# A change to a kernel

A Trainium2 kernel in raw Bass. Each change is traced through the code before it is run; then its result is given, and at the end why.

## The inputs

From the reference program:

~~~python
D_MODEL = 1024
BATCH = 1
SEQ = 512
DEPTH = 1
HEAD_DIM = 64
NSA_HEADS = 8
NSA_GROUPS = 2
NSA_REP = NSA_HEADS // NSA_GROUPS
CMP_BLOCK = 32
CMP_STRIDE = 16
CMP_HIDDEN = 256
SEL_BLOCK = 64
SEL_TOPK = 16
NSA_WINDOW = 512
NSA_QBLOCK = 128
SWA_HEADS = 8
SWA_KV_HEADS = 2
SWA_REP = SWA_HEADS // SWA_KV_HEADS
SWA_WINDOW = 128
SWA_QBLOCK = 128
D_FF = 4 * D_MODEL
NUM_BUCKETS = 32
MAX_DISTANCE = 1024
N_BIAS_HEADS = NSA_HEADS + SWA_HEADS
RMS_EPS = 1e-6
NSA_Q_DIM = NSA_HEADS * HEAD_DIM
NSA_KV_DIM = NSA_GROUPS * HEAD_DIM
SWA_Q_DIM = SWA_HEADS * HEAD_DIM
SWA_KV_DIM = SWA_KV_HEADS * HEAD_DIM
IN_SIZES = (NSA_Q_DIM,) + (NSA_KV_DIM,) * 6 + (3 * NSA_HEADS, SWA_Q_DIM, SWA_KV_DIM, SWA_KV_DIM, D_MODEL, D_MODEL)
IN_DIM = int(sum(IN_SIZES))
IN_OFFSETS = tuple(int(o) for o in np.cumsum(IN_SIZES)[:-1])
DEPTH_2 = 2
GRID_W = 64
CTX_LEN = 256
A_HEADS = D_MODEL // (2 * HEAD_DIM)
A_WIDTH = A_HEADS * 2 * HEAD_DIM
A_IN_WIDTH = 4 * A_WIDTH
B_KV_HEADS = 4
def setup_inputs(seed=0):
    out = dict(first_inputs(seed))
    for name, value in second_inputs(seed + 1).items():
        if name != "x":
            out[name + "_2"] = value
    return out
def setup_inputs(seed=0):
    import zlib
    import numpy as np
    out = dict(_drawn_inputs(seed))
    spreads = {}
    factors = {'attn_sinks': 8.0,
     'b_mod_2': 7.546,
     'norm_g_2': 7.92,
     'a_lambda_q1_2': 8.0,
     'a_lambda_k1_2': 200.0,
     'a_lambda_q2_2': 3.334,
     'a_lambda_k2_2': 2.982,
     'a_subln_g_2': 8.0,
     'b_sink_2': 8.0,
     'final_g_2': 20.784}
    for name, (base, spread) in spreads.items():
        noise = np.random.default_rng([zlib.crc32(name.encode()), seed]).standard_normal(out[name].shape)
        drawn = base * np.exp(spread * noise) if base else spread * noise
        out[name] = jnp.asarray(drawn.astype(out[name].dtype))
    for name, factor in factors.items():
        out[name] = (out[name] * factor).astype(out[name].dtype)
    return out
~~~

## The kernel

This version passes the check below. Parts that the changes do not touch are left out, as marked.

~~~python
from contextlib import ExitStack
import concourse.bass as bass
from concourse import mybir
F32 = mybir.dt.float32
F32R = mybir.dt.float32r
ALU = mybir.AluOpType
ACT = mybir.ActivationFunctionType
AX = mybir.AxisListType
P = 128
D = 1024
KT = D // P
S = 512
C = 256
SC = S + C
QT = S // P
HD = 64
REP = 4
NCMP = 31
HID = 256
EPS = 1e-6
# ... lines 21 to 25 left out
MRAW = 4
# ... lines 27 to 32 left out
N_G = 16
N_UP = 8
N_OUT = 8
N_MLP = 64
N_MOD = 48
# ... lines 38 to 41 left out
U_UP = U_G + N_G
U_OUT = U_UP + N_UP
U_MLP = U_OUT + N_OUT
U_A = U_MLP + N_MLP
# ... lines 46 to 49 left out
U_END = U_BO + N_OUT
ATT_ORDER = [0, 1, 10, 11, 12, 2, 13, 3, 14, 4, 15, 5, 16, 6, 17, 7, 18, 8, 23, 9, 24, 19, 20, 21, 22]
U_TURN = 22
U_CPRE = [ATT_ORDER.index(5) + 1, ATT_ORDER.index(9) + 1]
# ... lines 54 to 60 stand in the diff
    KB = 1024
    with ExitStack() as ctx:
        def at(name, kb, shape, dt=F32):
            return nc.alloc_sbuf_tensor_at(name, shape, dt, offset=base + int(kb * KB))
        def sem(name):
            return ctx.enter_context(nc.semaphore(name))
# ... lines 67 to 69 left out
        x1h = at("x1h", 32, [P, KT, S], F32R)
        x1l = at("x1l", 48, [P, KT, S], F32R)
        x2h = at("x2h", 32, [P, KT, SC], F32R)
        x2l = at("x2l", 56, [P, KT, SC], F32R)
        hc = at("hc", 80, [P, KT, SC])
        c0 = 104
        ident = at("ident", c0, [P, P])
        ones = at("ones", c0 + 0.5, [P, P])
        small = at("small", c0 + 1, [P, 896])
        rstd = at("rstd", c0 + 4.5, [P, SC])
        sq = at("sq", c0 + 7.5, [P, 2, SC])
        sqsum = at("sqsum", c0 + 13.5, [P, SC])
# ... lines 82 to 146 left out
        tg_parts = [at("tg0", 64, [P, 4, 2, S]), at("tg1", z + 32, [P, 2, 2, S]), at("tg2", z + 72, [P, 2, 2, S])]
        tg = [tg_parts[0][:, m] if m < 4 else tg_parts[m // 2 - 1][:, m % 2] for m in range(8)]
        g_stage = at("g_stage", z + 80, [P, 3, S])
        f_t = at("f_t", z + 32, [P, KT, S])
# ... lines 151 to 154 left out
        mraw = at("mraw", z + 70, [P, MRAW, KT, P])
        crow = at("crow", z + 56, [P, 2, D])
# ... lines 157 to 163 stand in the diff
        o2 = at("o2", z, [P, KT, SC])
        a_q = [at("a_q0", z + 48, [P, SC]), at("a_q1", z + 24, [P, SC])]
# ... lines 166 to 171 left out
        cos_t = at("cos_t", z + 57, [P, S])
        sin_t = at("sin_t", z + 59, [P, S])
# ... lines 174 to 191 left out
        ps = ctx.enter_context(nc.psum_tensor("ps", [P, 8, 512], F32))
        cps = ps[:, 4:8].rearrange("p (v b) c -> p v (b c)", v=2)
        def pair(n):
            return ps[:, 2 * n:2 * n + 2].rearrange("p b c -> p (b c)")
        dbias = nc.dram_tensor("dbias", [16, 8, TBL], F32, kind="Internal").ap()
        half = KT // 2
        gates = nc.dram_tensor("gates", [8, P, 2, S], F32, kind="Internal").ap()
# ... lines 199 to 215 left out
        tab_in = sem("tab_in")
        ctx_in = sem("ctx_in")
# ... lines 218 to 224 stand in the diff
        def begin_after(eng, name):
            eng.wait_ge(phase_end, 3 * (PHASES.index(name) + 1))
        class Own:
            n = 0
        def done(ins):
            Own.n += 1
            ins.then_inc(v_self, 1)
        def settle(v):
            v.wait_ge(v_self, Own.n)
# ... lines 234 to 238 left out
        def split_high(act, u, i=None, step=0):
            if u >= U_END and i is None:
                return
            v = lambda c: c if i is None else i * step + c
            assert step % RAW == 0
            act.wait_ge(raw_in[u % RAW], 16 * (u // RAW + 1) if i is None else i * (16 * step // RAW) + 16 * (u // RAW + 1))
            if u < N_ATT + 1:
                if u >= SPL_ATT:
                    act.wait_ge(unit, u - SPL_ATT + 1)
            else:
                act.wait_ge(unit, v(u - SPL + 1))
            nc.scalar.activation(split(u)[0], raw[:, u % RAW], ACT.Copy).then_inc(w_hi, 1)
        def load_unit(sp, u, src, i=None, step=0):
# ... lines 252 to 256 left out
        def products(u, parts, k0=0, k1=KT, first=True, last=True):
            for k in range(k0, k1):
                for wi, w in enumerate(split(u)):
                    for o, xh, xl in parts:
                        mm = nc.tensor.matmul(o, w[:, k], xh(k), start=(first and k == k0 and wi == 0),
                                              stop=(last and k == k1 - 1 and wi == 1))
                    if wi == 0:
                        for o, xh, xl in parts:
                            mm = nc.tensor.matmul(o, w[:, k], xl(k), start=False, stop=False)
            return mm
# ... lines 267 to 270 left out
        def unit_done(eng, u, i=None, step=0):
            eng.wait_ge(unit, u + 1 if i is None else i * step + (u + 1))
        NORM_SEMS = ["src", "sq", "add", "mm", "ln", "r", "t", "hi", "lo"]
        class Norm:
            sems = {n: sem("norm_" + n) for n in NORM_SEMS}
            ends = dict.fromkeys(NORM_SEMS, 0)
            def __init__(self, **counts):
                self.base = dict(Norm.ends)
                for n in NORM_SEMS:
                    Norm.ends[n] += counts.get(n, 1 if n in ("mm", "ln", "r") else 8)
                self.src, self.sq, self.add, self.mm, self.ln, self.r, self.t, self.hi, self.lo = \
                    [Norm.sems[n] for n in NORM_SEMS]
            def wait(self, eng, name, count):
                eng.wait_ge(Norm.sems[name], self.base[name] + count)
        def square_tile(act, nm, k, src, n):
            if k >= 2:
                nm.wait(act, "add", k - 1)
            nc.scalar.activation(sq[:, k % 2, 0:n], src, ACT.Square).then_inc(nm.sq, 1)
# ... lines 289 to 295 left out
        def sum_features(pe, nm, n, bank, added=KT):
            nm.wait(pe, "add", added)
            mm = nc.tensor.matmul(ps[:, bank, 0:min(n, S)], ones[:], sqsum[:, 0:min(n, S)], start=True, stop=True)
            if n > S:
                mm = nc.tensor.matmul(ps[:, bank + 1, 0:n - S], ones[:], sqsum[:, S:n], start=True, stop=True)
            mm.then_inc(nm.mm, 1)
        def make_rstd(act, nm, n, bank):
            nm.wait(act, "mm", 1)
            src = ps[:, bank:bank + 2].rearrange("p b c -> p (b c)")[:, 0:n]
            nc.scalar.activation(rstd[:, 0:n], src, ACT.Ln, bias=eps_t[:], scale=1.0 / D).then_inc(nm.ln, 1)
            nm.wait(act, "ln", 1)
# ... lines 307 to 313 stand in the diff
        nm3b = Norm(add=0, mm=0)
        nm4 = Norm(src=0, add=4)
        nm4c = Norm(src=0, sq=0, add=0, mm=0, ln=0, r=0)
        sq_odd = sem("sq_odd")
        nm5 = Norm(src=0, hi=0, lo=0)
        n3_sum = sem("n3_sum")
        cvec = sem("cvec")
        epsh_ok = sem("epsh_ok")
# ... lines 322 to 327 left out
        gel_t = sem("gel_t")
        pr_mm = sem("pr_mm")
# ... lines 330 to 336 stand in the diff
        g_out = [sem(f"g_out{i}") for i in range(3)]
        gate_in = [sem(f"gate_in{i}") for i in range(2)]
        up_y = sem("up_y")
        up_hi = sem("up_hi")
        wo_free = [sem(f"wo_free{i}") for i in range(3)]
        wo_f = [sem(f"wo_f{i}") for i in range(3)]
# ... lines 343 to 346 left out
        ml_f = sem("ml_f")
        mod_in = [sem(f"mod_in{i}") for i in range(MRAW)]
        mod_mul = sem("mod_mul")
        crow_in = sem("crow_in")
        c_tanh = sem("c_tanh")
# ... lines 352 to 385 left out
        def attn_scores(pe, A, n, heads=range(REP)):
# ... lines 387 to 607 left out
        def steps2():
            out = []
            for kt in range(2):
                for i in range(QT):
# ... lines 612 to 616 left out
                    for rp in range(2):
                        out.append(dict(q=lambda j, qs=qs, kt=kt, rp=rp: b_q[halves(j % 2), kt * REP + 2 * rp + j // 2, qs],
# ... lines 619 to 625 left out
                                        first=True, end=True, last=(rp == 1),
# ... lines 627 to 630 left out
        A1 = Attn("at1", steps1(), 4, 512, sb1, pt1, 3, dict(act=fin1_act, dve=fin1_dve))
        A2 = Attn("at2", steps2(), 2, 1024, b_sb, b_pt, 3, dict(act=fin2_act, dve=fin2_dve))
        A2.k2 = sem("at2_hi")
        def gate_tiles(pe, x):
            for y in (2 * x, 2 * x + 1):
# ... lines 636 to 641 left out
                mm = products(u, [(ps[:, 5], lambda k: x1h[:, k, :], lambda k: x1l[:, k, :])], k, k + 1,
                              first=(k == 0), last=(k == KT - 1))
# ... lines 644 to 659 left out
        A1.tb = 1
        A1.between_pe, A1.between_act = gate_tiles, gate_out
# ... lines 662 to 664 left out
        def _(sp):
# ... lines 666 to 686 left out
            for u in range(RAW, N_ATT):
# ... lines 688 to 693 left out
                if RAW + 3 <= u < RAW + 19:
# ... lines 695 to 697 left out
                    sp.dma_start(strip_s[a:a + 8], bass.AP(dbias.tensor, 8 * 8 * TBL + 383 - a,
# ... lines 699 to 701 left out
            with sp.Fori(0, 3) as i:
                for j in range(4):
# ... lines 704 to 714 stand in the diff
                load_unit(sp, U_UP + j, t["w_up"][j])
            sp.dma_start(hc[:, :, 0:S], t["xT"]).then_inc(x_in[0], 16)
            sp.dma_start(hc[:, :, S:SC], t["ctxT"]).then_inc(ctx_in, 16)
            with sp.Fori(0, 2) as i:
                for j in range(4):
                    load_unit(sp, U_OUT + j, t["w_out"][bass.ds(i * 4 + j, 1)].rearrange("o p k m -> p (o k) m"), i, 4)
# ... lines 721 to 769 left out
        def _(pe):
# ... lines 771 to 789 left out
            for u in range(N_ATT):
                src = ATT_ORDER[u]
                split_ready(pe, u)
                if not IS_CMP[u]:
# ... lines 794 to 796 left out
                    if u == 0:
                        for k in range(KT):
                            nm1.wait(pe, "lo", k + 1)
                            mm = products(u, [(ps[:, 0], lambda k: x1h[:, k, :], lambda k: x1l[:, k, :])], k, k + 1,
                                          first=(k == 0), last=(k == KT - 1))
# ... lines 802 to 835 left out
            end_phase(pe, "prep")
            begin_after(pe, "prep")
# ... lines 838 to 844 stand in the diff
                if m >= 2:
                    pe.wait_ge(up_free, m - 1)
                split_ready(pe, U_UP + m)
                products(U_UP + m, [(ps[:, b], lambda k: o1h[:, k, :], lambda k: o1l[:, k, :])], 0, 4)
                products(U_UP + m, [(ps[:, b + 1], lambda k: o1h[:, k, :], lambda k: o1l[:, k, :])], 4, 8).then_inc(unit, 1)
            def staggered(pe, u0, tile_ready, parts):
                for k in range(KT + LAG):
                    for n in range(2):
                        c = k - n * LAG
                        if not 0 <= c < KT:
                            continue
                        if c == 0:
                            split_ready(pe, u0 + n)
                        if n == 0:
                            tile_ready(c)
                        mm = products(u0 + n, parts(n), c, c + 1, first=(c == 0), last=(c == KT - 1))
                        if c == KT - 1:
                            mm.then_inc(unit, 1)
            def out_products(n, u0, yh, yl, wide):
                with pe.Fori(0, 2) as i:
                    for j in range(4):
# ... lines 866 to 877 left out
                        else:
                            products(u0 + j, parts).then_inc(unit, 1)
            def y_parts(j):
                return [(ps[:, 6 + j % 2], lambda k: y1h[:, k, :], lambda k: y1l[:, k, :])]
            staggered(pe, U_OUT, lambda k: pe.wait_ge(up_free, k + 1), y_parts)
            for j in range(2, N_OUT):
# ... lines 884 to 904 stand in the diff
                            pe.wait_ge(ml_lo, i * 8 + 7)
                            products(u, [(ps[:, j % 4], lambda k: m_h[:, k, :], lambda k: m_l[:, k, :])], 0, 7, last=False)
                            pe.wait_ge(ml_lo, i * 8 + 8)
                            mm = products(u, [(ps[:, j % 4], lambda k: m_h[:, k, :], lambda k: m_l[:, k, :])], 7, 8, first=False)
# ... lines 909 to 920 stand in the diff
            nm3a.wait(pe, "add", KT - 1)
            nc.tensor.matmul(ps[:, 4], ones[:], sqsum[:, 0:S], start=True, stop=False)
            nm3a.wait(pe, "sq", KT)
            nc.tensor.matmul(ps[:, 4], ones[:], sq[:, 1, 0:S], start=False, stop=True).then_inc(nm3a.mm, 1)
            def first_ctx(j):
                split_ready(pe, U_A + j)
                return products(U_A + j, [(ps[:, 2 * j + 1, 0:C], lambda k: x2h[:, k, S:SC], lambda k: x2l[:, k, S:SC])])
            def first_x(j, k):
                return products(U_A + j, [(ps[:, 2 * j], lambda k: x2h[:, k, 0:S], lambda k: x2l[:, k, 0:S])], k, k + 1,
                                first=(k == 0), last=(k == KT - 1))
# ... lines 931 to 938 left out
            for k in range(KT + LAG):
                if k < KT:
                    nm3b.wait(pe, "lo", k + 1)
                    mm = first_x(0, k)
                    if k == KT - 1:
                        mm.then_inc(unit, 1)
# ... lines 945 to 951 stand in the diff
                    j, k = divmod(x, KT)
                    u = U_A + 4 * c + j
                    if k == 0:
                        split_ready(pe, u, i, 8)
                        if i is not None or c:
# ... lines 957 to 1009 left out
            def attend(head, more):
# ... lines 1011 to 1073 left out
                if not more:
                    dense(7)
                    assert pos[0] == N_OUT * (KT - 1)
            project((None, 0), 2 * KT, 2 * KT)
            all_heads(pe, attend)
            end_phase(pe, "heads")
# ... lines 1080 to 1086 stand in the diff
                    parts.append((ps[:, 2 * (u % 2) + 1, 0:C], lambda k: x2h[:, k, S:SC], lambda k: x2l[:, k, S:SC]))
                return parts
            staggered(pe, U_B, lambda k: nm4.wait(pe, "lo", k + 1), b_parts)
# ... lines 1090 to 1111 left out
        def _(act):
            for h in range(4):
                hs = slice(2 * h, 2 * h + 2)
# ... lines 1115 to 1128 left out
            for u in range(N_ATT):
# ... lines 1130 to 1136 left out
                if u in (0, 1):
                    act.wait_ge(raw_ev, u + 1)
                    for g in range(2):
                        for op in range(2):
                            src = vT[g * HD:(g + 1) * HD, u].rearrange("p (t o) -> p t o", o=2)[:, :, op]
# ... lines 1142 to 1148 left out
                if u == U_TURN - 1:
                    act.wait_ge(gel_t, 1)
                    nc.scalar.activation(gl2[:], gl1[:], ACT.Tanh, scale=GELU_C).then_inc(th_a, 1)
            split_high(act, N_ATT + 1)
            end_phase(act, "prep")
            begin_after(act, "prep")
            act.wait_ge(strips_in, 512)
# ... lines 1156 to 1163 stand in the diff
                act.wait_ge(up_y, m + 1)
# ... lines 1165 to 1179 stand in the diff
                act.dma_start(mraw[:, c], t["w_mod"][c].rearrange("p (k m) -> p k m", k=KT)).then_inc(mod_in[c], 16)
# ... lines 1181 to 1197 stand in the diff
                        nm3c.wait(act, "mm", 1)
                        nc.scalar.activation(rstd[:, S:SC], ps[:, 5, 0:C], ACT.Ln, bias=eps_t[:], scale=1.0 / D).then_inc(nm3c.ln, 1)
                        nm3c.wait(act, "ln", 1)
                        nc.scalar.activation(rstd[:, S:SC], rstd[:, S:SC], ACT.Exp, scale=-0.5).then_inc(nm3c.r, 1)
                    if last and k >= 0:
                        nm3c.wait(act, "t", k + 1)
                        shift_tile(k, 0, xn3, 1).then_inc(nm3c.hi, 1)
                    unit_done(act, U_MLP + j, i, 16)
                    if last and k == KT - 1:
                        act.wait_ge(ml_f, 4 + N_MLP)
                        square_tile(act, nm3a, k, f_t[:, k, :], S)
                    split_high(act, U_MLP + j + 2, i, 16)
                    if last and 0 <= k < KT - 1:
                        act.wait_ge(ml_f, 4 + N_MLP - KT + k + 1)
                        square_tile(act, nm3a, k, f_t[:, k, :], S)
                    if j < 8:
# ... lines 1214 to 1219 stand in the diff
                        act.dma_start(mraw[:, c % MRAW], t["w_mod"][bass.ds(i * 16 + c, 1)].rearrange("o p (k m) -> p (o k) m", k=KT)
                                      ).then_inc(mod_in[c % MRAW], 16)
                    elif j < 4:
                        for c in (2 * j, 2 * j + 1):
# ... lines 1224 to 1233 stand in the diff
            nc.scalar.activation(rstd[:, 0:S], varf[:], ACT.Ln).then_inc(nm3a.ln, 1)
            nm3a.wait(act, "ln", 1)
            nc.scalar.activation(rstd[:, 0:S], rstd[:, 0:S], ACT.Exp, scale=-0.5).then_inc(nm3a.r, 1)
            for k in range(KT):
                nm3b.wait(act, "src", k + 1)
# ... lines 1239 to 1245 left out
            def shifted(nm, l, ws):
                for k in range(KT):
                    nm.wait(act, "t", k + 1)
                    for w in ws:
                        ins = shift_tile(k, l, xn2, w)
                    ins.then_inc(nm.hi, 1)
# ... lines 1252 to 1265 stand in the diff
                    nc.scalar.activation(a_k[c % 2][:], src, ACT.Copy).then_inc(ha["k"], 1)
                elif j == 2:
# ... lines 1268 to 1274 stand in the diff
                    act.wait_ge(ha["o"], k + 1)
                nc.scalar.activation(x2h[:, k, :], o2[:, k, :], ACT.Copy).then_inc(ha["hi"], 1)
            def take_out(j):
                unit_done(act, U_AO + j)
# ... lines 1279 to 1347 left out
            for m in range(N_OUT):
# ... lines 1349 to 1354 left out
                elif m >= 2:
                    nm4.wait(act, "add", m // 2)
                nc.scalar.activation(sq[:, m % 2, :], hc[:, m, :], ACT.Square).then_inc(nm4.sq, 1)
            end_phase(act, "ao")
# ... lines 1359 to 1377 stand in the diff
                    nc.scalar.activation(b_vT[:, u - 10, :], pair(b)[:, 0:SC], ACT.Copy).then_inc(hb["free"], 1)
                else:
                    nc.scalar.activation(b_g[:, u - 12, :], ps[:, 2 * b], ACT.Tanh, scale=0.5).then_inc(hb["gt"], 1)
                    if u == 14:
                        pass
            end_phase(act, "bqkv")
# ... lines 1384 to 1395 left out
        def _(v):
# ... lines 1397 to 1445 left out
            for u in range(N_ATT):
# ... lines 1447 to 1455 left out
                if u in (0, 1):
# ... lines 1457 to 1459 left out
                    for g in range(2):
                        for op in range(2):
                            v.wait_ge(f_hi, 6 * u + 4)
                            src = vT[g * HD:(g + 1) * HD, u].rearrange("p (t o) -> p t o", o=2)[:, :, op]
# ... lines 1464 to 1523 left out
            done(nc.vector.tensor_scalar(lam, lame[:, 0:1], lame[:, 1:2], LAM_INIT, ALU.subtract, ALU.add))
            end_phase(v, "prep")
# ... lines 1526 to 1533 stand in the diff
                    v.wait_ge(gate_in[0], 16)
                if m == 2:
                    v.wait_ge(gate_in[1], 48)
                unit_done(v, U_UP + m)
                for h in range(2):
                    ins = nc.vector.scalar_tensor_tensor(out=tg[m][:, h, :], in0=tg[m][:, h, :], scalar=1.0,
# ... lines 1540 to 1544 left out
                nc.vector.scalar_tensor_tensor(out=y1l[:, m, :], in0=tg[m][:, 0, :], scalar=0.5, in1=y1h[:, m, :].bitcast(F32),
                                               op0=ALU.mult, op1=ALU.subtract).then_inc(up_free, 1)
# ... lines 1547 to 1557 stand in the diff
            v.wait_ge(x_in[0], 32)
            v.drain().then_inc(ml_f, 4)
            scaled = []
            for k in range(KT + 2):
                if k < KT:
                    done(nc.vector.scalar_tensor_tensor(out=f_t[:, k, :], in0=f_t[:, k, :],
# ... lines 1564 to 1566 left out
                if 1 <= k <= KT:
                    v.wait_ge(v_self, scaled[k - 1])
                    nc.vector.tensor_tensor(hc[:, k - 1, 0:S], hc[:, k - 1, 0:S], f_t[:, k - 1, :], ALU.add).then_inc(nm2b.src, 1)
                if k >= 2:
                    nm2b.wait(v, "hi", k - 1)
                    nc.vector.scalar_tensor_tensor(out=x1l[:, k - 2, :], in0=hc[:, k - 2, 0:S],
# ... lines 1573 to 1598 stand in the diff
                                                      in1=rstd[:, a:b], op0=ALU.mult, op1=ALU.mult)
            def low_tile(k, l, buf, w):
                a, b = ((0, S), (S, SC))[w]
# ... lines 1602 to 1612 stand in the diff
                        low_tile(k, 0, xn3, 1).then_inc(nm3c.lo, 1)
                    unit_done(v, U_MLP + j, i, 16)
                    if j < 8:
                        v.wait_ge(ml_relu, i * 8 + (j + 1))
                        nc.vector.scalar_tensor_tensor(out=msq[:, j % 2, :], in0=ps[:, j % 4], scalar=0.0, in1=relu[:, j % 2, :],
                                                       op0=ALU.max, op1=ALU.mult).then_inc(ml_sq, 1)
                        v.wait_ge(ml_hi, i * 8 + (j + 1))
                        nc.vector.tensor_tensor(m_l[:, j, :], msq[:, j % 2, :], m_h[:, j, :].bitcast(F32),
# ... lines 1621 to 1628 stand in the diff
                        for c in (2 * j, 2 * j + 1):
                            nm3c.wait(v, "sq", c + 1)
                            if c:
                                nm3c.wait(v, "add", c)
                                nc.vector.tensor_tensor(sqsum[:, S:SC], sqsum[:, S:SC], sq[:, c % 2, S:SC], ALU.add).then_inc(nm3c.add, 1)
                            else:
                                nc.vector.tensor_copy(sqsum[:, S:SC], sq[:, 0, S:SC]).then_inc(nm3c.add, 1)
                    if not last:
                        c = j
                        v.wait_ge(mod_in[c % MRAW], i * (16 * 16 // MRAW) + 16 * (c // MRAW + 1))
                        nc.vector.memset(tick[:, 2:3], 0.0)
                        for w in range(2):
                            v.wait_ge(mod_mul, i * 32 + (2 * c + w + 2))
                            nc.vector.memset(tick[:, w:w + 1], 0.0)
                            nc.vector.tensor_tensor_reduce(
# ... lines 1644 to 1668 stand in the diff
                                           op1=ALU.add).then_inc(varf_ok, 1)
            nm3a.wait(v, "r", 1)
            scaled = []
            for k in range(KT + 1):
                if k < KT:
                    done(nc.vector.scalar_tensor_tensor(out=f_t[:, k, :], in0=f_t[:, k, :],
# ... lines 1675 to 1680 left out
            def modulated(nm, l, buf, ws):
# ... lines 1682 to 1687 left out
                for k in range(KT):
                    if k >= 2:
                        nm.wait(v, "lo", k - 1)
# ... lines 1691 to 1693 left out
                    if k:
# ... lines 1695 to 1702 stand in the diff
                wait_head(v, ready, head, 1, 1)
                wait_head(v, "ro", head, 2, n)
                nc.vector.tensor_tensor(ropea[:, 2, :], x[:, 0:S], cos_t[:], ALU.mult).then_inc(ha["c"], 1)
                nc.vector.stream_shuffle(ropea[:, 0, :], x[:, 0:S], SHUFFLE).then_inc(ha["c"], 1)
                wait_head(v, "c", head, 6, 3 * n + 2)
                nc.vector.tensor_tensor(ropea[:, 1, :], ropea[:, 0, :], sin_t[:], ALU.mult).then_inc(ha["c"], 1)
# ... lines 1709 to 1719 left out
                nc.vector.tensor_tensor(g[:], g[:], pair(3)[:, 0:SC], ALU.mult).then_inc(ha["on"], 1)
# ... lines 1721 to 1729 left out
                nc.vector.tensor_tensor(x2l[:, k, :], o2[:, k, :], x2h[:, k, :].bitcast(F32), ALU.subtract).then_inc(ha["lo"], 1)
# ... lines 1731 to 1735 left out
                nc.vector.tensor_tensor(x2l[:, k, :], o2[:, k, :], x2h[:, k, :].bitcast(F32), ALU.subtract).then_inc(ha["lo"], 1)
# ... lines 1737 to 1792 left out
            def residual(n, l, u0, wide, nm):
                v.drain().then_inc(wo_free[n], 2)
                for j in range(KT):
                    unit_done(v, u0 + j)
                    gcol = mod[:, l * 24 + 16 + j, :]
                    for w, a, b in ((0, 0, S), (1, S, SC))[0:1 + wide]:
                        src = (pair(j % 2) if wide else ps[:, j % 2])[:, a:b]
                        ins = nc.vector.scalar_tensor_tensor(out=hc[:, j, a:b], in0=src, scalar=gcol[:, w:w + 1],
# ... lines 1801 to 1806 left out
            for m in range(N_OUT):
# ... lines 1808 to 1813 left out
                for w, a, b in ((0, 0, S), (1, S, SC)):
                    ins = nc.vector.scalar_tensor_tensor(out=hc[:, m, a:b], in0=pair(m % 2)[:, a:b], scalar=gcol[:, w:w + 1],
                                                         in1=hc[:, m, a:b], op0=ALU.mult, op1=ALU.add)
                ins.then_inc(wo_free[1], 1)
                if m % 2:
                    nm4.wait(v, "sq", m)
                    if m == 1:
                        nc.vector.tensor_copy(sqsum[:], sq[:, 0, :]).then_inc(nm4.add, 1)
                    else:
                        nm4.wait(v, "add", m // 2)
                        nc.vector.tensor_tensor(sqsum[:], sqsum[:], sq[:, 0, :], ALU.add).then_inc(nm4.add, 1)
# ... lines 1825 to 1839 stand in the diff
                    nc.vector.stream_shuffle(ropeb[:, 0, :], x, SHUFFLE)
                    done(nc.vector.tensor_tensor(ropeb[:, 2, :], x, cos_t[:], ALU.mult))
                    settle(v)
                    done(nc.vector.tensor_tensor(ropeb[:, 1, :], ropeb[:, 0, :], sin_t[:], ALU.mult))
# ... lines 1844 to 1849 stand in the diff
                                                   op0=ALU.add, op1=ALU.mult).then_inc(hb["free"], 1)
                if u == 13:
                    for n in range(2):
                        v.wait_ge(hb["vt"], n + 1)
                        nc.vector.tensor_copy(b_v[:, :, n * P:(n + 1) * P],
                                              pair(2)[:, 0:SC].rearrange("p (b d) -> p b d", b=6)).then_inc(hb["ve"], 1)
# ... lines 1856 to 1870 left out
def _tables():
# ... lines 1872 to 1897 left out
    cos, sin = np.cos(ang).astype(f), np.sin(ang).astype(f)
    sin = np.where((feat % 32 < 16)[:, None], -sin, sin)
    return dict(ident=np.eye(P, dtype=f), onehot=onehot, selrows=selrows, cmask=cmask, bm0=bm0, bm1=bm1,
                cos=np.concatenate([cos, cos], 0), sin=np.concatenate([sin, sin], 0))
# ... lines 1902 to 1950 left out
        crow=np.stack([np.asarray(c_2)[0], np.asarray(c_ctx_2)], 0),
# ... lines 1952 to 1967 left out
~~~

## The check

Each version is built for the chip and then run in the instruction-level simulator with its race detector on. The run must end, and the outputs must be finite and agree with the reference within bounds. A version can fail by a data race, a semaphore race, a deadlock, NaN or inf, wrong values, a read of memory that it has not written, or a refusal by the build. The simulator fills memory that was never written with NaN and refuses most reads of bytes that still belong to an earlier tile. The race detector takes semaphore waits and drains, with what follows from them, as order. Queue order serves between TensorE's matmuls and transposes, except in the row-tile case below; on another engine it does not order a compute instruction's write after an earlier compute instruction's read, whatever the distance. It also counts as data races, when nothing orders them, two engines on one PSUM bank and 32-partition quadrant, reads included; two matmuls from different row tiles of one tiling mode into one bank and quadrant; and two Pool instructions in which different Q7 cores both read or both write the same 16 partitions, the cores being counted from each operand's start partition. A wait on an engine's compute instruction covers its earlier compute instructions. Most reads of SBUF or PSUM bytes last written under another tensor's name are refused, padding included.

## Change 1, to the kernel above

~~~diff
--- before.py
+++ after.py
@@ -54,7 +54,7 @@
 IS_CMP = [2 <= s < 10 for s in ATT_ORDER]
 PLAIN = [sum(not c for c in IS_CMP[:u]) for u in range(N_ATT + 1)]
 G_MIX_PRE, G_MIX_POST, G_MLP_PRE, G_MLP_POST, G_A, G_B, G_FINAL = range(7)
-LAG = 4
+LAG = 6
 SHUFFLE = [(i + 16) % 32 for i in range(32)]
 def build(nc, t, out):
     base = 16512
@@ -157,7 +157,7 @@
         ctanh = at("ctanh", z + 48, [P, 2, D])
         terms = at("terms", z + 64, [P, D])
         xn2 = at("xn2", z + 64, [P, 2, SC])
-        xn3 = at("xn3", z + 56, [P, 2, SC])
+        xn3 = at("xn3", z + 70, [P, 2, SC])
         sumh = at("sumh", z + 68, [P, S])
         epsh = at("epsh", z + 64, [P, S])
         varf = at("varf", z + 66, [P, S])
@@ -218,7 +218,7 @@
         out_done = sem("out_done")
         v_self = sem("v_self")
         block = ctx.enter_context(nc.Block())
-        PHASES = ["prep", "nsa", "wout", "norm2", "norm3", "heads", "ao", "norm4", "bqkv", "battn"]
+        PHASES = ["prep", "wout", "heads", "ao", "bqkv", "battn"]
         phase_end = sem("phase_end")
         def end_phase(eng, name):
             eng.drain().then_inc(phase_end, 1)
@@ -307,7 +307,7 @@
             nc.scalar.activation(rstd[:, 0:n], rstd[:, 0:n], ACT.Exp, scale=-0.5).then_inc(nm.r, 1)
         none = dict(src=0, t=0, hi=0, lo=0)
         nm1 = Norm(src=0, t=0)
-        nm2a = Norm(**none, sq=0, add=10)
+        nm2a = Norm(**none, sq=0, add=KT + 1)
         nm2b = Norm(t=0, ln=0, r=0)
         nm3c = Norm(src=0)
         nm3a = Norm(**none, add=KT - 1)
@@ -330,7 +330,6 @@
         pr_ev = sem("pr_ev")
         up_free = sem("up_free")
         up_v = sem("up_v")
-        f_zero = sem("f_zero")
         g_tanh = sem("g_tanh")
         g_copy = sem("g_copy")
         g_norm = sem("g_norm")
@@ -704,11 +703,14 @@
                     load_unit(sp, U_G + 4 + j, t["w_g"][bass.ds(i * 4 + 4 + j, 1)].rearrange("o p k m -> p (o k) m"), i, 4)
             for j in range(RAW):
                 load_unit(sp, U_UP + j, t["w_up"][j])
-            begin_after(sp, "nsa")
+            sp.wait_ge(A1.m, REP * len(A1.steps))
+            for i in range(3):
+                sp.wait_ge(g_out[i], 16 * len(range(i, N_G // 2, 3)))
+            sp.dma_start(tg_parts[0][:, 0:2], gates[0:2].rearrange("m p h s -> p m h s")).then_inc(gate_in[0], 16)
+            sp.dma_start(tg_parts[0][:, 2:4], gates[2:4].rearrange("m p h s -> p m h s")).then_inc(gate_in[1], 16)
+            sp.wait_ge(A1.ol, A1.grp[-1])
             for i in range(3):
                 sp.wait_ge(g_out[i], 16 * len(range(i, N_G, 3)))
-            sp.dma_start(tg_parts[0][:, 0:2], gates[0:2].rearrange("m p h s -> p m h s")).then_inc(gate_in[0], 16)
-            sp.dma_start(tg_parts[0][:, 2:4], gates[2:4].rearrange("m p h s -> p m h s")).then_inc(gate_in[1], 16)
             for i in (1, 2):
                 sp.dma_start(tg_parts[i][:], gates[2 * i + 2:2 * i + 4].rearrange("m p h s -> p m h s")).then_inc(gate_in[1], 16)
             for j in range(RAW, N_UP):
@@ -838,7 +840,6 @@
             attn_pe(pe, A1)
             for x in range(A1.blk[-1], N_G * KT // 2):
                 gate_tiles(pe, x)
-            end_phase(pe, "nsa")
             pe.wait_ge(A1.ol, A1.grp[-1])
             for m in range(N_UP):
                 b = 2 * (m % 2)
@@ -884,21 +885,17 @@
                 split_ready(pe, U_OUT + j)
                 pe.wait_ge(wo_free[0], j + 1)
                 products(U_OUT + j, y_parts(j)).then_inc(unit, 1)
-            sum_features(pe, nm2a, S, 4, KT + 2)
+            nm2a.wait(pe, "add", KT + 1)
+            nc.tensor.matmul(ps[:, 3], ones[:], sqsum[:, 0:S], start=True, stop=False)
+            pe.wait_ge(wo_free[0], KT + 2)
+            nc.tensor.matmul(ps[:, 3], ones[:], sq[:, 1, 0:S], start=False, stop=True).then_inc(nm2a.mm, 1)
             end_phase(pe, "wout")
-            begin_after(pe, "wout")
-            end_phase(pe, "norm2")
             def mlp(i, js):
                 for j in js:
                     u = U_MLP + j
                     split_ready(pe, u, i, 16)
                     pe.wait_ge(ml_f, i * 16 + (j + 1))
-                    if j == 0:
-                        for k in range(KT):
-                            nm2b.wait(pe, "lo", k + 1)
-                            mm = products(u, [(ps[:, 0], lambda k: x1h[:, k, :], lambda k: x1l[:, k, :])], k, k + 1,
-                                          first=(k == 0), last=(k == KT - 1))
-                    elif j < 8:
+                    if j < 8:
                         mm = products(u, [(ps[:, j % 4], lambda k: x1h[:, k, :], lambda k: x1l[:, k, :])])
                     else:
                         if j == 8:
@@ -909,12 +906,16 @@
                         else:
                             mm = products(u, [(ps[:, j % 4], lambda k: m_h[:, k, :], lambda k: m_l[:, k, :])])
                     mm.then_inc(unit, 1)
-            with pe.Fori(0, 3) as i:
+            staggered(pe, U_MLP, lambda k: nm2b.wait(pe, "lo", k + 1),
+                      lambda n: [(ps[:, n], lambda k: x1h[:, k, :], lambda k: x1l[:, k, :])])
+            mlp(0, range(2, 16))
+            with pe.Fori(1, 3) as i:
                 mlp(i, range(16))
+            mlp(3, range(3))
             pe.wait_ge(mod_ev, 4)
             nm2b.wait(pe, "add", KT)
             nc.tensor.matmul(ps[:, 6], ones[:], sumh[:], start=True, stop=True).then_inc(nm2b.mm, 1)
-            mlp(3, range(5))
+            mlp(3, range(3, 5))
             nm3c.wait(pe, "add", KT)
             nc.tensor.matmul(ps[:, 5, 0:C], ones[:], sqsum[:, S:SC], start=True, stop=True).then_inc(nm3c.mm, 1)
             mlp(3, range(5, 16))
@@ -945,7 +946,6 @@
                 if k >= LAG:
                     mm = first_x(1, k - LAG)
             mm.then_inc(unit, 1)
-            end_phase(pe, "norm3")
             def project(head, pos, n):
                 i, c = head
                 for x in range(pos, pos + n):
@@ -1080,7 +1080,6 @@
             last_out()
             end_phase(pe, "ao")
             begin_after(pe, "ao")
-            end_phase(pe, "norm4")
             def b_parts(u):
                 parts = [(ps[:, 2 * (u % 2)], lambda k: x2h[:, k, 0:S], lambda k: x2l[:, k, 0:S])]
                 if 8 <= u < 12:
@@ -1156,8 +1155,6 @@
             attn_act(act, A1)
             for x in range(A1.blk[-1], 4 * N_G + 2):
                 gate_out(act, x)
-            end_phase(act, "nsa")
-            begin_after(act, "nsa")
             for m in range(N_UP):
                 unit_done(act, U_UP + m)
                 split_high(act, U_UP + m + 2)
@@ -1165,15 +1162,20 @@
                 nc.scalar.activation(y1h[:, m, :], tg[m][:, 0, :], ACT.Copy, scale=0.5).then_inc(up_hi, 1)
             act.dma_start(crow[:].rearrange("p v k -> p (v k)"), bass.AP(t["crow"].tensor, 0, [[0, P], [1, 2 * D]])
                           ).then_inc(crow_in, 16)
-            with act.Fori(0, 2) as i:
-                for j in range(4):
-                    unit_done(act, U_OUT + j, i, 4)
-                    split_high(act, U_OUT + j + 2, i, 4)
-                    nc.scalar.activation(f_t[:, bass.ds(i * 4 + j, 1), :].rearrange("p a s -> p (a s)"), ps[:, 6 + j % 2],
-                                         ACT.Copy).then_inc(wo_f[0], 1)
-                    nm2a.wait(act, "add", i * 4 + (j + 1))
-                    nc.scalar.activation(sq[:, j % 2, 0:S], ps[:, 6 + j % 2], ACT.Square).then_inc(wo_free[0], 1)
-            make_rstd(act, nm2a, S, 4)
+            def keep(j):
+                nc.scalar.activation(f_t[:, j, :], ps[:, 6 + j % 2], ACT.Copy).then_inc(wo_f[0], 1)
+            for j in range(N_OUT):
+                unit_done(act, U_OUT + j)
+                split_high(act, U_OUT + j + 2)
+                if j < N_OUT - 1:
+                    keep(j)
+                nm2a.wait(act, "add", j + 1)
+                nc.scalar.activation(sq[:, j % 2, 0:S], ps[:, 6 + j % 2], ACT.Square).then_inc(wo_free[0], 1)
+                if j == 2:
+                    act.wait_ge(crow_in, 16)
+                    nc.scalar.activation(ctanh[:], crow[:], ACT.Tanh, scale=0.5).then_inc(c_tanh, 1)
+            keep(N_OUT - 1)
+            make_rstd(act, nm2a, S, 3)
             end_phase(act, "wout")
             begin_after(act, "wout")
             for c in range(MRAW - 1):
@@ -1181,17 +1183,11 @@
             for k in range(KT):
                 nm2b.wait(act, "src", k + 1)
                 nc.scalar.activation(x1h[:, k, :], hc[:, k, 0:S], ACT.Copy, scale=gains[:, G_MLP_PRE, k:k + 1]).then_inc(nm2b.hi, 1)
-            for k in range(KT):
-                square_tile(act, nm2b, k, hc[:, k, 0:S], S)
-            act.wait_ge(crow_in, 16)
-            nc.scalar.activation(ctanh[:], crow[:], ACT.Tanh, scale=0.5).then_inc(c_tanh, 1)
-            end_phase(act, "norm2")
-            begin_after(act, "norm2")
             act.wait_ge(mod_ev, 1)
             def shift_tile(k, l, buf, w):
                 a, b = ((0, S), (S, SC))[w]
                 return nc.scalar.activation(x2h[:, k, a:b], buf[:, k % 2, a:b], ACT.Identity, bias=mod[:, l * 24 + k, w:w + 1])
-            def mlp(i, last):
+            def mlp(i, first, last):
                 for j in range(16):
                     k = j - 8
                     if last and j == 5:
@@ -1214,6 +1210,8 @@
                         nc.scalar.activation(relu[:, j % 2, :], ps[:, j % 4], ACT.Relu).then_inc(ml_relu, 1)
                         act.wait_ge(ml_sq, i * 8 + (j + 1))
                         nc.scalar.activation(m_h[:, j, :], msq[:, j % 2, :], ACT.Copy).then_inc(ml_hi, 1)
+                    if first and k >= 0:
+                        square_tile(act, nm2b, k, hc[:, k, 0:S], S)
                     if not last:
                         c = j + MRAW - 1
                         act.wait_ge(mod_mul, i * 32 + 2 * j + 2)
@@ -1224,10 +1222,13 @@
                             if c >= 2:
                                 nm3c.wait(act, "add", c - 1)
                             nc.scalar.activation(sq[:, c % 2, S:SC], hc[:, c, S:SC], ACT.Square).then_inc(nm3c.sq, 1)
-            with act.Fori(0, 3) as i:
-                mlp(i, False)
+            mlp(0, True, False)
+            with act.Fori(1, 3) as i:
+                mlp(i, False, False)
             act.wait_ge(ctx_in, 16)
-            mlp(3, True)
+            act.dma_start(cos_t[:], t["cos"]).then_inc(tab_in, 16)
+            act.dma_start(sin_t[:], t["sin"]).then_inc(tab_in, 16)
+            mlp(3, False, True)
             for c in range(MRAW - 1):
                 act.wait_ge(mod_in[c], 16 * (N_MOD // MRAW + 1))
             act.wait_ge(varf_ok, 1)
@@ -1252,14 +1253,13 @@
             for k in range(KT):
                 nm3b.wait(act, "t", k + 1)
                 shift_tile(k, 0, xn3, 0).then_inc(nm3b.hi, 1)
-            end_phase(act, "norm3")
-            begin_after(act, "norm3")
-            act.dma_start(cos_t[:], t["cos"]).then_inc(tab_in, 16)
-            act.dma_start(sin_t[:], t["sin"]).then_inc(tab_in, 16)
             def take(head, j, ahead):
                 i, c = head
                 unit_done(act, U_A + 4 * c + j, i, 8)
-                src = pair(j if i is None and c == 0 and j < 3 else 0)[:, 0:SC]
+                begins = i is None and c == 0
+                src = pair(j if begins and j < 3 else 0)[:, 0:SC]
+                if begins:
+                    split_high(act, U_A + j + 2)
                 if j == 0:
                     nc.scalar.activation(a_q[c % 2][:], src, ACT.Copy, scale=-0.125).then_inc(ha["q"], 1)
                 elif j == 1:
@@ -1268,7 +1268,7 @@
                     nc.scalar.activation(a_vT[:], src, ACT.Copy).then_inc(ha["v"], 1)
                 else:
                     nc.scalar.activation(a_g[c % 2][:], src, ACT.Tanh, scale=0.5).then_inc(ha["gt"], 1)
-                if ahead:
+                if ahead and not begins:
                     split_high(act, U_A + 4 * c + j + 2, i, 8)
             def high(k):
                 if k >= KT - 2:
@@ -1359,19 +1359,16 @@
             begin_after(act, "ao")
             make_rstd(act, nm4, SC, 6)
             shifted(nm4, 1, (0,))
-            end_phase(act, "norm4")
-            begin_after(act, "norm4")
             act.dma_start(bm0[:], t["bm0"]).then_inc(tab_in, 16)
             act.dma_start(bm1[:], t["bm1"]).then_inc(tab_in, 16)
             for u in range(N_B):
-                if u < KT:
-                    nm4c.wait(act, "t", u + 1)
-                    shift_tile(u, 1, xn2, 1).then_inc(nm4c.hi, 1)
                 unit_done(act, U_B + u)
                 split_high(act, U_B + u + 2)
                 b = u % 2
                 if u < 8:
                     nc.scalar.activation(b_q[:, u, :], ps[:, 2 * b], ACT.Copy, scale=-0.125).then_inc(hb["free"], 1)
+                    nm4c.wait(act, "t", u + 1)
+                    shift_tile(u, 1, xn2, 1).then_inc(nm4c.hi, 1)
                 elif u < 10:
                     nc.scalar.activation(b_k[:, u - 8, :], pair(b)[:, 0:SC], ACT.Copy).then_inc(hb["free"], 1)
                 elif u < 12:
@@ -1526,8 +1523,6 @@
             begin_after(v, "prep")
             v.wait_ge(strips_in, 512)
             attn_dve(v, A1)
-            end_phase(v, "nsa")
-            begin_after(v, "nsa")
             for m in range(N_UP):
                 b = m % 2
                 if m == 0:
@@ -1547,11 +1542,17 @@
             nc.vector.memset(sqsum[:, 0:S], 0.0).then_inc(nm2a.add, 2)
             nm2a.wait(v, "add", 2)
             v.drain().then_inc(wo_free[0], 2)
-            with v.Fori(0, 2) as i:
-                for j in range(4):
-                    v.wait_ge(wo_free[0], i * 4 + (j + 3))
-                    nm2a.wait(v, "add", i * 4 + (j + 2))
-                    nc.vector.tensor_tensor(sqsum[:, 0:S], sqsum[:, 0:S], sq[:, j % 2, 0:S], ALU.add).then_inc(nm2a.add, 1)
+            for j in range(N_OUT - 1):
+                v.wait_ge(wo_free[0], j + 3)
+                nm2a.wait(v, "add", j + 2)
+                nc.vector.tensor_tensor(sqsum[:, 0:S], sqsum[:, 0:S], sq[:, j % 2, 0:S], ALU.add).then_inc(nm2a.add, 1)
+            v.wait_ge(c_tanh, 1)
+            v.wait_ge(wo_f[0], N_OUT)
+            for w in range(2):
+                for h in range(2):
+                    hs = slice(h * 512, (h + 1) * 512)
+                    done(nc.vector.scalar_tensor_tensor(out=cps[:, w, hs], in0=ctanh[:, w, hs], scalar=1.0, in1=crow[:, w, hs],
+                                                        op0=ALU.add, op1=ALU.mult))
             nm2a.wait(v, "r", 1)
             end_phase(v, "wout")
             begin_after(v, "wout")
@@ -1573,26 +1574,9 @@
                                                    scalar=gains[:, G_MLP_PRE, k - 2:k - 1],
                                                    in1=x1h[:, k - 2, :].bitcast(F32), op0=ALU.mult,
                                                    op1=ALU.subtract).then_inc(nm2b.lo, 1)
-            for k in range(KT):
-                nm2b.wait(v, "sq", k + 1)
-                if k == 0:
-                    nc.vector.tensor_copy(sumh[:], sq[:, 0, 0:S]).then_inc(nm2b.add, 1)
-                else:
-                    nm2b.wait(v, "add", k)
-                    nc.vector.tensor_tensor(sumh[:], sumh[:], sq[:, k % 2, 0:S], ALU.add).then_inc(nm2b.add, 1)
-            nc.vector.memset(f_t[:], 0.0).then_inc(f_zero, 1)
-            end_phase(v, "norm2")
-            begin_after(v, "norm2")
-            v.wait_ge(c_tanh, 1)
-            for w in range(2):
-                for h in range(2):
-                    hs = slice(h * 512, (h + 1) * 512)
-                    done(nc.vector.scalar_tensor_tensor(out=cps[:, w, hs], in0=ctanh[:, w, hs], scalar=1.0, in1=crow[:, w, hs],
-                                                        op0=ALU.add, op1=ALU.mult))
             settle(v)
             v.drain().then_inc(mod_mul, 2)
             v.drain().then_inc(mod_ev, 1)
-            v.wait_ge(f_zero, 1)
             def x_tile(k, l, buf, w):
                 a, b = ((0, S), (S, SC))[w]
                 return nc.vector.scalar_tensor_tensor(out=buf[:, k % 2, a:b], in0=hc[:, k, a:b], scalar=mulx[:, l, w, k:k + 1],
@@ -1602,11 +1586,19 @@
                 return nc.vector.scalar_tensor_tensor(out=x2l[:, k, a:b], in0=buf[:, k % 2, a:b],
                                                       scalar=mod[:, l * 24 + k, w:w + 1], in1=x2h[:, k, a:b].bitcast(F32),
                                                       op0=ALU.add, op1=ALU.subtract)
-            def mlp(i, last):
+            def mlp(i, first, last):
                 for j in range(16):
                     k = j - 8
+                    if last and j == 4:
+                        nm2b.wait(v, "mm", 1)
+                        done(nc.vector.tensor_scalar(varf[:], ps[:, 6], 1.0 / D, EPS, ALU.mult, ALU.add))
+                        settle(v)
+                        nc.vector.scalar_tensor_tensor(out=epsh[:], in0=varf[:], scalar=EPS, in1=varf[:], op0=ALU.mult,
+                                                       op1=ALU.mult).then_inc(epsh_ok, 1)
                     if last and k >= 0:
                         if k == 0:
+                            for c in range(MRAW - 1):
+                                v.wait_ge(mod_in[c], 16 * (N_MOD // MRAW + 1))
                             nm3c.wait(v, "r", 1)
                         x_tile(k, 0, xn3, 1).then_inc(nm3c.t, 1)
                         nm3c.wait(v, "hi", k + 1)
@@ -1621,8 +1613,16 @@
                                                 ALU.subtract).then_inc(ml_lo, 1)
                         v.wait_ge(ml_lo, i * 8 + (j + 1))
                         nc.vector.memset(esk[:, 0:1], 0.0).then_inc(ml_f, 1)
+                    elif first:
+                        nc.vector.tensor_copy(f_t[:, k, :], ps[:, j % 4]).then_inc(ml_f, 1)
+                        nm2b.wait(v, "sq", k + 1)
+                        if k == 0:
+                            nc.vector.tensor_copy(sumh[:], sq[:, 0, 0:S]).then_inc(nm2b.add, 1)
+                        else:
+                            nm2b.wait(v, "add", k)
+                            nc.vector.tensor_tensor(sumh[:], sumh[:], sq[:, k % 2, 0:S], ALU.add).then_inc(nm2b.add, 1)
                     else:
-                        nc.vector.tensor_tensor(f_t[:, j - 8, :], ps[:, j % 4], f_t[:, j - 8, :], ALU.add).then_inc(ml_f, 1)
+                        nc.vector.tensor_tensor(f_t[:, k, :], ps[:, j % 4], f_t[:, k, :], ALU.add).then_inc(ml_f, 1)
                         if last and k < KT - 1:
                             add_square(v, nm3a, k, S)
                     if last and j < 4:
@@ -1644,25 +1644,24 @@
                                 out=terms[:], in0=mraw[:, c % MRAW].rearrange("p k m -> p (k m)"), in1=cps[:, w, :],
                                 scale=0.5, scalar=0.0, op0=ALU.mult, op1=ALU.add,
                                 accum_out=mcol[:, c, w:w + 1]).then_inc(mod_mul, 1)
-            with v.Fori(0, 3) as i:
-                mlp(i, False)
+            def mod_add(i):
                 v.wait_ge(mod_mul, i * 32 + 34)
                 nc.vector.tensor_tensor(mod[:, bass.ds(i * 16, 16), :], mcol,
                                         bmod[:, bass.ds(i * 16, 16)].unsqueeze(2).to_broadcast([P, 16, 2]),
                                         ALU.add).then_inc(mod_ev, 1)
+            mlp(0, True, False)
+            mod_add(0)
+            with v.Fori(1, 3) as i:
+                mlp(i, False, False)
+                mod_add(i)
             v.wait_ge(mod_ev, 4)
             for l in range(2):
                 for w in range(2):
                     done(nc.vector.scalar_tensor_tensor(out=mulx[:, l, w, :], in0=mod[:, l * 24 + 8:l * 24 + 16, w], scalar=1.0,
                                                         in1=gains[:, G_A + l, :], op0=ALU.add, op1=ALU.mult))
             settle(v)
-            nm2b.wait(v, "mm", 1)
-            done(nc.vector.tensor_scalar(varf[:], ps[:, 6], 1.0 / D, EPS, ALU.mult, ALU.add))
-            settle(v)
-            nc.vector.scalar_tensor_tensor(out=epsh[:], in0=varf[:], scalar=EPS, in1=varf[:], op0=ALU.mult,
-                                           op1=ALU.mult).then_inc(epsh_ok, 1)
             v.wait_ge(ctx_in, 16)
-            mlp(3, True)
+            mlp(3, False, True)
             v.wait_ge(epsh_ok, 1)
             nm3a.wait(v, "mm", 1)
             nc.vector.scalar_tensor_tensor(out=varf[:], in0=ps[:, 4], scalar=1.0 / D, in1=epsh[:], op0=ALU.mult,
@@ -1695,8 +1694,6 @@
                         low(k - 1)
                 low(KT - 1)
             modulated(nm3b, 0, xn3, (0,))
-            end_phase(v, "norm3")
-            begin_after(v, "norm3")
             v.wait_ge(tab_in, 32)
             def rotate(head, n, ready):
                 x = (a_q, a_k)[n][head[1] % 2]
@@ -1825,15 +1822,11 @@
             end_phase(v, "ao")
             begin_after(v, "ao")
             modulated(nm4, 1, xn2, (0,))
-            end_phase(v, "norm4")
-            begin_after(v, "norm4")
             for u in range(N_B):
                 if u < KT:
                     if u >= 2:
                         nm4c.wait(v, "lo", u - 1)
                     x_tile(u, 1, xn2, 1).then_inc(nm4c.t, 1)
-                    nm4c.wait(v, "hi", u + 1)
-                    low_tile(u, 1, xn2, 1).then_inc(nm4c.lo, 1)
                 if u < 10:
                     x = b_q[:, u, :] if u < 8 else b_k[:, u - 8, 0:S]
                     v.wait_ge(hb["free"], u + 1)
@@ -1844,6 +1837,9 @@
                     settle(v)
                     done(nc.vector.tensor_tensor(x, ropeb[:, 1, :], ropeb[:, 2, :], ALU.add))
                     settle(v)
+                    if u < KT:
+                        nm4c.wait(v, "hi", u + 1)
+                        low_tile(u, 1, xn2, 1).then_inc(nm4c.lo, 1)
                 elif u >= 12:
                     v.wait_ge(hb["gt"], u - 11)
                     nc.vector.scalar_tensor_tensor(out=b_g[:, u - 12, :], in0=b_g[:, u - 12, :], scalar=1.0, in1=ps[:, 2 * (u % 2)],
~~~

### Trace

1. The hunks, in order.
- `LAG` 4→6. `xn3` moves z+56→z+70 (onto `mraw`). `PHASES` loses nsa, norm2, norm3 and norm4.
- `nm2a` add count 10→9. `f_zero` is removed.
- SP: `begin_after("nsa")` becomes waits on `A1.m`, `g_out` and `A1.ol`, around the `tg` loads.
- PE: the last square goes straight into bank 3. The first two MLP units are staggered. The `sumh` sum moves inside mlp(3).
- ACT: the wout loop is unrolled with `keep`. `ctanh` is made in wout, the `nm2b` squares in mlp(0), the cos/sin loads before mlp(3). `take` splits earlier. The `nm4c` shift comes after the q copy.
- DVE: `cps` is made in wout. `f_t` is copied in the first pass. `sumh` moves into mlp(0), `varf`/`epsh` to j=4 of mlp(3). The low tile comes after rotation in bqkv.

2. Phase counts. Each removed name loses one `end_phase` on PE, ACT and DVE, so each kept phase still has 3 increments; wout waits for 6. PE no longer waits for wout. Can it write early? Its next matmul into bank 0 follows `nm2b.wait(pe, "lo", 1)`, which DVE increments after its own `begin_after(v, "wout")`. Bank 1 follows in the same PE queue. Closed.

3. SP loads. `range(i, 8, 3)` gives 3, 3, 2 stores, so 48, 48, 32; later the full counts. `gate_in[0]` receives 16. `gate_in[1]` receives 16+32=48, as DVE waits. `tg_parts[0]` takes 64..80 KiB after `A1.m`; `tg1`, `tg2` and `hc` wait for `A1.ol`. Who uses 64..80 in attention, what `A1.m` counts, and which tile goes to which half of `gates` stand in left-out lines. Nothing printed contradicts them.

4. Removed nsa barrier on ACT and DVE. Both begin with `unit_done(U_UP + m)`. PE reaches that unit after `pe.wait_ge(A1.ol, A1.grp[-1])` and all gate tiles. PE had no `begin_after("nsa")` before either. The waits carry the order.

5. Sum of wout. `add` gets 2 from the memset, then 7 adds: 9 = KT+1. Square j waits for j+1: for j=2 that is 3, the add of square 0, which frees slot 0; for j=7 it is 8, the add of square 5. PE waits for add 9 and then `wo_free[0]` 10 = 2+8, so `sq[:, 1]` holds square 7. Could squares alone meet PE's wait for 3 at j=2? At most two squares exist then, giving 2, so the drain is included. Bank 3 was last read by DVE in the up products, all before `up_free` 8, which PE waited for. `make_rstd` slices 0:512 of banks 3..4, bank 3 only.

6. `cps` covers banks 4..7, and PE and ACT use 6 and 7 in wout. DVE waits for `wo_f[0]` 8, which only `keep(7)` gives, after square 7 on the ACT queue; a wait on a compute instruction covers the engine's earlier compute instructions. Squares and keeps have left both banks and PE has finished them. The gate reads of bank 5 lie earlier on ACT too. PE's last sum is in bank 3: no collision. The VectorE write is fp32, a 4-byte dtype, as the Trainium skill's PSUM page requires.

7. `ctanh` takes z+48..56 while y products run. Could `y1h` or `y1l` (16 KiB each) lie there? `f_t` fills z+32..48 and `crow` z+56..64, both written in wout by the passing version with y live, so no 16 KiB tile fits over z+48..56 between them. ACT waits for `crow_in` 16 first.

8. MLP start. Staggering runs k=0..13: unit 0 ends at k=7, unit 1 at k=13, in order. The skipped `ml_f` waits were 1 and 2, covered by the drain's 4 before any `lo`. j=2 waits 3. j=4 waits 5, the end of j=0 in bank 0.

9. First pass of `f_t`. The copy overwrites what the residual read; `settle(v)` and two drains on DVE stand between. It increments `ml_f` 8 times, total 4+16=20 after pass 0. The i=1 accumulation reads it after DVE's own `ml_lo` waits, which cover the copy; the Vector page warns that queue order alone does not make this safe.

10. Squares in mlp(0). At j=10 (k=2) ACT waits for add 1, which DVE gives at j=8. DVE at j waits for the square of the same j, and ACT then waits for `mod_mul` 2j+2, the reductions through j-1. No cycle. Last k=7: `add` is 8, which PE awaits. `sumh` at z+68..70 is clear of `terms`, z+64..68, and of `mraw`.

11. mlp(3). PE runs j=0..2, then waits for `mod_ev` 4 (1+3), sums into bank 6, whose `cps` reads are over, then j=3. DVE waits for that sum only at j=4. `varf` and `epsh` overlay `terms`, dead since `mod_ev` 4. `nm3c` gives its own `mm` later on the same PE queue, so the shared semaphore stays ordered.

12. New `xn3`, 6 KiB at z+70..76, is over `mraw` slots 0 and 1. Loads number 3+48=51: 13 in slots 0..2. DVE waits for 16·13=208 on slots 0..2 before its first `x_tile`; its own reductions ended earlier. cos/sin at z+57..61 lie in the old `xn3` range, free during mlp(3); `crow` died in wout.

13. Removed norm3 barrier. ACT's `take` follows the unit whose last product waited for `nm3b` lo 8, so DVE has left `f_t` and `xn3`. In `take`, the split of U_A+j+2 follows `unit_done`. `ahead` for the first head is set in left-out lines.

14. bqkv. DVE: `x_tile(u)`, wait `free` u+1, rotate, wait `hi` u+1, low. ACT: copy, wait `t` u+1, shift. Trips u=0, 3, 7 advance without a cycle. Slot u%2 is rewritten after lo u-1. `nm4c` lo 8 now needs unit 7, and only u=8..11 use context columns. The PE wait and the place of `ropeb` are left out.

15. Weighing. The riskiest new access is the `cps` write into banks 6 and 7 in wout, closed by `v.wait_ge(wo_f[0], N_OUT)`. The `xn3` move is closed by the `mod_in` waits. What remains rests on unseen addresses and the `A1.m` count. The forecast is that it passes.

Verdict before the run: it passes the check (chance of passing: 77 in 100).

### Result

The version passed the check.

## Why change 1 passed

A near version failed with a data race:

~~~text
RaceCondition: Single-core race (core 0)
WRITE(xn3_112) without proper synchronization with prior op WRITE(mraw_107) that updates mod_in0 to 208, but this WRITE only waited on mod_in0 >= 192. The prior op is SDMA packets on HWDGE queue of Activation (qActDynamicHW) engines 0,1,2,3,4,5,6,7,8,9,10,11,12,13,14,15 (#69 on engine 0).
[cut]
~~~

From that version to this one:

~~~diff
--- before.py
+++ after.py
@@ -219,5 +219,5 @@
         v_self = sem("v_self")
         block = ctx.enter_context(nc.Block())
-        PHASES = ["prep", "wout", "heads", "ao", "norm4", "bqkv", "battn"]
+        PHASES = ["prep", "wout", "heads", "ao", "bqkv", "battn"]
         phase_end = sem("phase_end")
         def end_phase(eng, name):
@@ -1360,6 +1360,4 @@
             make_rstd(act, nm4, SC, 6)
             shifted(nm4, 1, (0,))
-            end_phase(act, "norm4")
-            begin_after(act, "norm4")
             act.dma_start(bm0[:], t["bm0"]).then_inc(tab_in, 16)
             act.dma_start(bm1[:], t["bm1"]).then_inc(tab_in, 16)
@@ -1600,4 +1598,6 @@
                     if last and k >= 0:
                         if k == 0:
+                            for c in range(MRAW - 1):
+                                v.wait_ge(mod_in[c], 16 * (N_MOD // MRAW + 1))
                             nm3c.wait(v, "r", 1)
                         x_tile(k, 0, xn3, 1).then_inc(nm3c.t, 1)
@@ -1823,6 +1823,4 @@
             begin_after(v, "ao")
             modulated(nm4, 1, xn2, (0,))
-            end_phase(v, "norm4")
-            begin_after(v, "norm4")
             for u in range(N_B):
                 if u < KT:
~~~

The place most easily broken is the move of `xn3` to z+70. It takes 2·768·4 bytes, 6 KiB, so z+70..76. That covers 4 KiB slot 0 of `mraw` and half of slot 1.

ACT starts 3 loads (`for c in range(MRAW - 1)`) and then 48 in the loops, always three ahead. Of 51 loads, slots 0, 1 and 2 get 13 each, slot 3 gets 12. The thirteenth ones are never reduced. DVE's own wait, `i * (16 * 16 // MRAW) + 16 * (c // MRAW + 1)`, ends at 128+64=192, while the last load brings its semaphore to 208. ACT's wait for 208 stands after `mlp(3, False, True)`, too late for DVE's context tiles.

The added `v.wait_ge(mod_in[c], 16 * (N_MOD // MRAW + 1))` at `k == 0` makes DVE wait for 208 before the first `x_tile`. The near version lacks these two lines. Its message names exactly that gap: WRITE(xn3_112) against WRITE(mraw_107), "updates mod_in0 to 208", "only waited on mod_in0 >= 192". The message names slot 0 only; slot 1 is likely open the same way. The deciding rule comes from the check and the message, and the Trainium skill's page "DMA: Bandwidth & Descriptors" agrees: only the full count means that the data has landed.

The trace in hindsight. Step 12 decided it: 3+48=51 loads, 13 in slots 0..2, and DVE's wait for 208 before the first `x_tile`; the recount agrees. Step 15 ranked the `cps` write above this move, though the near run shows that the `mod_in` waits were the needed ones. Steps 3, 13 and 14 rested partly on left-out lines: what `A1.m` counts, who uses 64..80 KiB, `ahead`, and the place of `ropeb`. The pass shows that the checker found no fault there. The trace did not test the `bm0` and `bm1` loads that lost the norm4 barrier; their addresses are left out, and the pass settles them for the simulator only. Chip behaviour is not run.

To carry over. When a buffer is moved onto a prefetch ring, count the loads started beyond the last one consumed, and check that the new writer's engine waits for the final semaphore value of each overlapped slot, or is ordered after those loads by what follows from another wait.
